# One hybrid layer: attention plus convolution, then a 32-expert routed feed-forward

A Trainium2 kernel in raw Bass, and a series of changes to it. Each change is traced through the code, then its result is given.

The kernel carries 576 token columns in five row chunks through a normalised input projection, an attention branch and a 31-tap convolution branch, an output projection added into `x`, and a router with 32 experts. Each engine has its own instruction stream, and semaphores that producers raise and consumers wait on are the order between streams. The large SBUF buffers `low`, `cw` and `big` are cut into views that later phases reuse. The experts run as 16 pairs with tiles of 64 tokens in a ring of three slots: the Pool gathers rows, the tensor engine turns and multiplies them, the scalar and vector engines apply the gate, and the Pool scatters the result. Experts with more than 64 tokens are finished by the `more` functions, which `each_further_tile` runs a number of times that it reads from `cnt`.

## The inputs

The reference program's inputs, by name, type and shape:

~~~text
x_prompt: float32 [1, 512, 1024]
x_sample: float32 [1, 32, 1024]
cache_k: float32 [1, 1, 1024, 8, 64]
cache_v: float32 [1, 1, 1024, 8, 64]
cache_conv: float32 [1, 1, 30, 512]
meta_tokens: float32 [16, 1024]
g_mix: float32 [1, 1024]
w_in: float32 [1, 1024, 2560]
conv_w: float32 [1, 31, 512]
conv_b: float32 [1, 512]
conv_ln_g: float32 [1, 512]
conv_ln_b: float32 [1, 512]
g_sb: float32 [1, 512]
w_out: float32 [1, 1024, 1024]
g_ffn: float32 [1, 1024]
w_router_group: float32 [1, 1024, 4]
b_router_group: float32 [1, 4]
w_router_expert: float32 [1, 1024, 32]
b_router_expert: float32 [1, 32]
w_expert_in: float32 [1, 32, 1024, 512]
w_expert_out: float32 [1, 32, 256, 1024]
g_final: float32 [1024]
~~~

## The kernel

This version passes the check below. Parts that the changes do not touch are left out, as marked.

~~~python
from contextlib import ExitStack
import concourse.bass as bass
from concourse import mybir
ALU = mybir.AluOpType
ACT = mybir.ActivationFunctionType
AX = mybir.AxisListType
F32 = mybir.dt.float32
BF16 = mybir.dt.bfloat16
I32 = mybir.dt.int32
U32 = mybir.dt.uint32
P = 128
D = 1024
KD = D // P
CC = 512
NI = CC // P
HEADS, HD = 8, 64
META, SEQ, TS, PAST = 16, 512, 32, 1024
TP = META + SEQ
S0 = TP + 16
COLS = S0 + TS
HALF = COLS // 2
ROWS = [P, P, P, P, COLS - 4 * P]
NC = len(ROWS)
TAPS = 31
HIST = TAPS - 1
UW = HIST + TP + HIST + TS
US = HIST + TP
EPS = 1e-6
NEG = -1.0e30
ZCLAMP = 30.0
NG, EPG, NE, FE = 4, 8, 32, 256
TILE = 64
NTILE = COLS // TILE
BIGF = 65536.0
PAIRS = NE // 2
RING = 3
LN_VAR, LN_ROOT = 4, 7
LAG = 5
WSLOTS = 6
def build(nc, x_prompt, x_sample, cache_k, cache_v, cache_conv, meta, g_mix, w_in, conv_w, conv_b,
          ln_g, ln_b, g_sb, w_out, g_ffn, w_rg, b_rg, w_re, b_re, w_ei, w_eo, g_fin,
          y_p, y_s, nk_p, nv_p, ncv_p, nk_s, nv_s, ncv_s):
    with ExitStack() as ctx:
        def sb(name, shape, dt=F32):
            return ctx.enter_context(nc.sbuf_tensor(name, shape, dt))
        def sem(name):
            return ctx.enter_context(nc.semaphore(name))
        ps = ctx.enter_context(nc.psum_tensor("ps", [P, 8, 512], F32))
        x = sb("x", [P, NC, D])
        low = sb("low", [P, 14256])
        cw = sb("cw", [P, 8192])
        big = sb("big", [P, 4 * 6144])
        lowf = low[:, :]
        ht = lowf[:, 0:4608].rearrange("p (k t) -> p k t", k=KD)
        qk = lowf[:, 4608:9216].rearrange("p (k t) -> p k t", k=KD)
        vflat = lowf[:, 9216:11776]
        v = vflat.rearrange("p (c n) -> p c n", c=NC)
        uflat = lowf[:, 11776:14256]
        u = uflat.rearrange("p (i t) -> p i t", i=NI)
        ident = sb("ident", [P, P])
        ntri = sb("ntri", [P, P])
        nones = sb("nones", [P, P])
        identb = sb("identb", [P, P], BF16)
        negb = sb("negb", [P, P], BF16)
        tril = sb("tril", [P, P], BF16)
        onesb = sb("onesb", [P, P], BF16)
        vt = sb("vt", [P, 24])
        cwt = sb("cwt", [P, NI, TAPS])
        stat = sb("stat", [P, 48])
        stat_o = sb("stat_o", [P, NC * HEADS])
        nhalf = sb("nhalf", [P, 1])
        valid = sb("valid", [P, NC])
        bias36 = sb("bias36", [P, NG + NE])
        mixt = ht
        qt = qk[:, 0:NI, :]
        kt = qk[:, NI:2 * NI, :]
        h2t = qk
        ckt = cw[:, 0:4096].rearrange("p (i s) -> p i s", i=NI)
        cv = cw[:, 4096:8192].rearrange("p (b c) -> p b c", b=8)
        wout = cw[:, :].rearrange("p (k n) -> p k n", k=8)
        def part(lo, n):
            return big[:, lo:lo + n]
        win = [part(s * 1024, 1024).rearrange("p (k n) -> p k n", k=KD) for s in range(WSLOTS)]
        wv = part(6144, 4096).rearrange("p (k n) -> p k n", k=KD)
        ckraw = part(10240, 4096).rearrange("p (b c) -> p b c", b=8)
        conv = part(14336, 4 * (UW - HIST)).rearrange("p (i t) -> p i t", i=NI)
        yc = part(16704, NI * COLS).rearrange("p (i t) -> p i t", i=NI)
        ot = part(19008, NC * CC).rearrange("p (c n) -> p c n", c=NC)
        h1 = [part(21568 + 1024 * b, 1024) for b in range(2)]
        sgm = part(23616, COLS)
        vecrow = part(24192, P)
        lnsq = part(0, NI * COLS).rearrange("p (i t) -> p i t", i=NI)
        lnv = part(12288, COLS)
        lnt = part(12864, COLS)
        lnr = part(13440, COLS)
        convrow = part(10240, CC)
        histrow = part(10752, CC)
        sq1 = part(14336, D)
        za = [part(3072 + 512 * b, 512) for b in range(3)]
        el = [part(4608 + 512 * b, 512) for b in range(3)]
        wt = [part(6144 + 512 * b, 512) for b in range(3)]
        cs = [part(7680 + 512 * b, 512) for b in range(2)]
        ko = [part(8704 + 512 * b, 512) for b in range(2)]
        co = [part(9728, 512), part(10240, 512)]
        osq = part(10752, NC * CC).rearrange("p (c n) -> p c n", c=NC)
        h2 = [vflat[:, 0:1024], uflat[:, 0:1024]]
        gff = uflat[:, 1024:2048]
        sq2 = vflat[:, 1024:2048]
        wrt = vflat[:, 2048:2048 + KD * (NG + NE)].rearrange("p (k n) -> p k n", k=KD)
        slots = [part(6144 * q, 6144) for q in range(4)] + [lowf[:, 6144 * q:6144 * q + 6144] for q in range(2)]
        wi = [t[:, 0:4096].rearrange("p (k n) -> p k n", k=KD) for t in slots]
        wo = [t[:, 4096:6144].rearrange("p (k n) -> p k n", k=2) for t in slots]
        xg = [cw[:, 1024 * b:1024 * b + 1024] for b in range(3)]
        yg = [cw[:, 3072 + 1024 * b:4096 + 1024 * b] for b in range(3)]
        rest = lowf[:, 12288:14256]
        xt = [t.rearrange("p (k t) -> p k t", k=KD) for t in (cw[:, 6144:7168], cw[:, 7168:8192], rest[:, 0:1024])]
        sil = [rest[:, 1024 + 128 * b:1152 + 128 * b].rearrange("p (k t) -> p k t", k=2) for b in range(2)]
        act2 = [rest[:, 1280 + 128 * b:1408 + 128 * b].rearrange("p (k t) -> p k t", k=2) for b in range(2)]
        tab = rest[:, 1536:1536 + 4 * PAIRS].rearrange("p (g f) -> p g f", f=4)
        idx = [rest[:, 1600 + b:1601 + b].bitcast(I32) for b in range(3)]
        oidx = [rest[:, 1604 + b:1605 + b].bitcast(I32) for b in range(3)]
        gat = [rest[:, 1608 + b:1609 + b] for b in range(3)]
        more_tab = rest[0:TILE, 1612:1616]
        fill = cw[:, 0:576]
        def rt(lo, n):
            return cw[:, 1024 + lo:1024 + lo + n]
        lg = rt(0, NC * 36).rearrange("p (c n) -> p c n", c=NC)
        lm = rt(256, NC * NE)
# ... lines 129 to 149 left out
        h2_dram = nc.dram_tensor("h2_dram", (COLS, D), F32, kind="Internal").ap()
        tab_dram = nc.dram_tensor("tab_dram", (COLS * NE, 4), F32, kind="Internal").ap()
        y_dram = nc.dram_tensor("y_dram", (2 * COLS, D), F32, kind="Internal").ap()
# ... lines 153 to 269 left out
        N_CONST = 18
# ... lines 271 to 282 left out
        NS = len(steps)
# ... lines 284 to 286 left out
        def pair_loop(eng, step, tail=0):
            for g in range(RING):
                step(g, g, 0)
            rounds = (PAIRS - tail) // RING
            with eng.Fori(1, rounds) as n:
                for s in range(RING):
                    step(n * RING + s, s, n)
            for g in range(rounds * RING, PAIRS):
                step(g, g % RING, g // RING)
        def peeled(g):
            return isinstance(g, int)
        def each_further_tile(eng, tile):
            eng.wait_ge(ent_ready, 1)
            most = eng.value_load(cnt[0:1, NE:NE + 1], min_val=0, max_val=COLS)
            with eng.If(most > TILE):
                n = eng.alloc_register("tiles")
                eng.reg_mov(n, 0)
                with eng.Fori(0, NE) as e:
                    tokens = eng.value_load(cnt[0:1, bass.ds(e, 1)], min_val=0, max_val=COLS)
                    with eng.If(tokens > TILE):
                        tiles = eng.snap((tokens + (TILE - 1)) // TILE, min_val=2, max_val=NTILE)
                        with eng.Fori(1, tiles) as t:
                            tile(eng.snap(n, min_val=0, max_val=2 * NTILE), e, t)
                            eng.reg_add(n, n, 1)
        @block.sync
        def _(sp):
# ... lines 313 to 334 left out
            for j, lo in enumerate(starts):
                if j >= WSLOTS:
                    sp.wait_ge(proj_done, j - WSLOTS + 1)
                sp.dma_start(win[j % WSLOTS], w3[:, :, lo:lo + P]).then_inc(win_loaded[j % WSLOTS], 16)
                if j == WSLOTS:
                    sp.wait_ge(small_ready, 3)
# ... lines 341 to 365 left out
            sp.wait_ge(small_stored, 16 * 8)
            sp.dma_start(wrt[:, :, 0:NG], w_rg[0].rearrange("(k p) n -> p k n", p=P)).then_inc(router_loaded, 16)
            sp.dma_start(wrt[:, :, NG:], w_re[0].rearrange("(k p) n -> p k n", p=P)).then_inc(router_loaded, 16)
            sp.dma_start(gff, g_ffn[0:1].broadcast_to([P, D])).then_inc(router_loaded, 16)
            sp.dma_start(bias36[:, 0:NG], b_rg[0:1].broadcast_to([P, NG])).then_inc(router_loaded, 16)
            sp.dma_start(bias36[:, NG:], b_re[0:1].broadcast_to([P, NE])).then_inc(router_loaded, 16)
            def load_wi(g, s, half):
                q = 2 * s + half
                if not peeled(g) or g >= RING:
                    sp.wait_ge(gu_done, (g - RING) * 2 + half + 1)
                e = bass.ds(g * 2 + half, 1)
                sp.dma_start(wi[q], w_ei[0, e].rearrange("a (k p) n -> p (a k) n", p=P)).then_inc(wi_loaded[q], 16)
            def load_wo(g, s):
                if not peeled(g) or g >= RING:
                    sp.wait_ge(y_done, g - RING + 1)
                for half in range(2):
                    q = 2 * s + half
                    e = bass.ds(g * 2 + half, 1)
                    sp.dma_start(wo[q], w_eo[0, e].rearrange("a (k p) n -> p (a k) n", p=P)).then_inc(wo_loaded[q], 16)
            load_wi(0, 0, 0)
            load_wi(0, 0, 1)
# ... lines 387 to 405 left out
            def step(g, s):
                load_wi(g, s, 0)
                load_wo(g - 1, (s - 1) % RING)
                load_wi(g, s, 1)
# ... lines 410 to 416 left out
            load_wo(PAIRS - 1, (PAIRS - 1) % RING)
            def more(n, e, t):
                sp.wait_ge(more_free, n + 1)
                sp.dma_start(more_tab, tab_dram[bass.ds(t * (TILE * NE), TILE * NE), :].rearrange(
                    "(s m) f -> s m f", m=NE)[:, bass.ds((e % 2) * PAIRS + e // 2, 1), :].rearrange(
                    "s m f -> s (m f)")).then_inc(more_loaded, 16)
                sp.dma_start(wi[0], w_ei[0, bass.ds(e, 1)].rearrange("a (k p) n -> p (a k) n", p=P)).then_inc(more_loaded, 16)
                sp.dma_start(wo[0], w_eo[0, bass.ds(e, 1)].rearrange("a (k p) n -> p (a k) n", p=P)).then_inc(more_loaded, 16)
            each_further_tile(sp, more)
            sp.wait_ge(experts_done, 1)
# ... lines 427 to 446 left out
        def _(pool):
            done = [0]
            def const(ins):
                done[0] += 1
                ins.then_inc(const_ready, 1)
            def settled():
                pool.wait_ge(const_ready, done[0])
# ... lines 454 to 466 left out
            def keep(t, op, mult, fill=0.0):
                const(pool.affine_select(out=t, in_=t, pattern=[[-mult, P]], compare_op=op, fill=fill,
                                         base=0, channel_multiplier=mult))
# ... lines 470 to 477 left out
            def root(t):
                roots[0] += 1
                pool.wait_ge(var_ready, roots[0])
                pool.tensor_tensor(t, t, nhalf[0:t.shape[0], :].broadcast_to(list(t.shape)), ALU.pow).then_inc(rstd_ready, 1)
# ... lines 482 to 516 left out
            pool.memset(fill, BIGF).then_inc(zero_ready, 1)
            pool.iota(io32, [[1, NE]], base=0, channel_multiplier=0, allow_small_or_imprecise_dtypes=True).then_inc(zero_ready, 1)
            pool.iota(ecol, [[1, PAIRS], [PAIRS, 2]], base=0, channel_multiplier=0, allow_small_or_imprecise_dtypes=True).then_inc(zero_ready, 1)
            pool.iota(io4, [[1, NG]], base=0, channel_multiplier=0, allow_small_or_imprecise_dtypes=True).then_inc(zero_ready, 1)
            pool.iota(colid, [[P, NC]], base=0, channel_multiplier=1, allow_small_or_imprecise_dtypes=True).then_inc(zero_ready, 1)
            pool.memset(lg[:, 4, :], 0.0).then_inc(zero_ready, 1)
            pool.memset(ent[0], 0.0).then_inc(zero_ready, 1)
# ... lines 524 to 540 left out
            def gather(g, s):
                if not peeled(g) or g >= RING:
                    pool.wait_ge(xg_turned, g - RING + 1)
                pool.tensor_copy(idx[s], tab[:, bass.ds(g, 1), 0:1].rearrange("p a f -> p (a f)")).then_inc(idx_ready, 1)
                pool.wait_ge(idx_ready, g + 1)
                pool.sem_inc(pool_passed, 1)
                pool.indirect_dma_start(
                    out=xg[s], out_offset=None, in_=h2_dram,
                    in_offset=bass.IndirectOffsetOnAxis(ap=idx[s].bitcast(U32), axis=0),
                    bounds_check=COLS - 1, oob_is_err=False).then_inc(gathered[s], 16)
            def gates(g, s):
                if not peeled(g) or g >= RING:
                    pool.wait_ge(yg_ready, g - RING + 1)
                pool.tensor_copy(gat[s], tab[:, bass.ds(g, 1), 2:3].rearrange("p a f -> p (a f)")).then_inc(gat_ready, 1)
            def scatter(g, s, n):
                if not peeled(g) or g >= RING:
# ... lines 557 to 559 left out
                pool.wait_ge(yg_ready, g + 1)
                pool.sem_inc(pool_passed, 1)
                pool.indirect_dma_start(
                    out=y_dram, out_offset=bass.IndirectOffsetOnAxis(ap=oidx[s].bitcast(U32), axis=0),
                    in_=yg[s], in_offset=None, bounds_check=2 * COLS - 1,
                    oob_is_err=False).then_inc(scattered[s], 16)
            def step(g, s, n):
                gather(g, s)
                gates(g - LAG + RING, (s - LAG) % RING)
                scatter(g - LAG, (s - LAG) % RING, n - 2 if s < LAG - RING else n - 1)
            for g in range(RING):
                gather(g, g)
                gates(g, g)
            for g in range(RING, LAG):
                gather(g, g % RING)
            for g in range(LAG, 3 * RING):
                step(g, g % RING, g // RING)
            with pool.Fori(3, PAIRS // RING) as n:
                for s in range(RING):
                    step(n * RING + s, s, n)
            for g in range(PAIRS // RING * RING, PAIRS):
                step(g, g % RING, g // RING)
            for g in range(PAIRS - LAG, PAIRS):
                if g + RING < PAIRS:
                    gates(g + RING, g % RING)
                scatter(g, g % RING, g // RING)
            for b in range(3):
                pool.wait_ge(scattered[b], 16 * len(range(b, PAIRS, 3)))
            def more(n, e, t):
                pool.wait_ge(more_loaded, n * 48 + 48)
                pool.sem_inc(pool_passed, 1)
                pool.tensor_copy(idx[0][0:TILE], more_tab[:, 0:1]).then_inc(more_idx, 1)
                pool.tensor_copy(oidx[0][0:TILE], more_tab[:, 1:2]).then_inc(more_idx, 1)
                pool.wait_ge(more_idx, n * 2 + 2)
                pool.sem_inc(pool_passed, 1)
                pool.indirect_dma_start(
                    out=xg[0][0:TILE], out_offset=None, in_=h2_dram,
                    in_offset=bass.IndirectOffsetOnAxis(ap=idx[0][0:TILE].bitcast(U32), axis=0),
                    bounds_check=COLS - 1, oob_is_err=False).then_inc(more_gathered, 16)
                pool.wait_ge(more_scaled, n + 1)
                pool.sem_inc(pool_passed, 1)
                pool.indirect_dma_start(
                    out=y_dram, out_offset=bass.IndirectOffsetOnAxis(ap=oidx[0][0:TILE].bitcast(U32), axis=0),
                    in_=yg[0][0:TILE], in_offset=None, bounds_check=2 * COLS - 1,
                    oob_is_err=False).then_inc(more_scattered, 16)
                pool.wait_ge(more_scattered, n * 16 + 16)
                pool.sem_inc(more_free, 1)
            pool.sem_inc(more_free, 1)
            each_further_tile(pool, more)
            pool.sem_inc(experts_done, 1)
            for c in range(NC):
                w = ROWS[c]
# ... lines 612 to 617 left out
        def _(pe):
            pe.wait_ge(const_ready, N_CONST)
            pe.wait_ge(vec_loaded, 16 * 5)
            pe.transpose(ps[:, 4, 0:24], vecrow[0:24, :], ident[0:24, 0:24]).then_inc(small_turned, 1)
            def turn_input(c):
                w = ROWS[c]
                pe.wait_ge(h_ready, c + 1)
                if c >= 2:
                    pe.wait_ge(ht_ready, c - 1)
                pt = ps[:, 2 * (c % 2):2 * (c % 2) + 2, :].rearrange("p b (k t) -> p (b k) t", t=P)
                for k in range(KD):
                    mm = pe.transpose(pt[:, k, 0:w], h1[c % 2][0:w, P * k:P * k + P], ident[0:w, 0:w])
                mm.then_inc(h_turned, 1)
            def values(c):
                if c == 0:
                    pe.wait_ge(wv_loaded, 16)
                    pe.wait_ge(small_ready, 3)
                if c >= 2:
                    pe.wait_ge(v_ready, c - 1)
                w = ROWS[c]
                pe.wait_ge(ht_ready, c + 1)
                for k in range(KD):
                    mm = pe.matmul(ps[0:w, 4 + c % 2, :], ht[:, k, P * c:P * c + w], wv[:, k, :],
                                   start=k == 0, stop=k == KD - 1)
                mm.then_inc(v_done, 1)
# ... lines 643 to 658 left out
            for j in range(16):
                pe.wait_ge(win_loaded[j % WSLOTS], 16 * (j // WSLOTS + 1))
                if 2 <= j < 10 and j % 2 == 0:
                    pe.wait_ge(sig_done, (j - 2) // 2 + 1)
# ... lines 663 to 688 left out
            def scores(s):
# ... lines 690 to 692 left out
                if "h" in st:
# ... lines 694 to 696 left out
                    pe.matmul(z[:, 0:P], identb[:, :], negb[:, :], start=False, stop=True,
                              skip_group_check=True).then_inc(z_ready, 1)
                    return
                q0, p0, (r0, r1) = st["q0"], st["p0"], st["rows"]
# ... lines 701 to 718 left out
            def reduce_later(s):
# ... lines 720 to 731 left out
                pe.matmul(z[r0:r1, 0:n], ntri[r0:r1, r0:r1], el[s % 3][r0:r1, 0:n], start=False, stop=True,
                          skip_group_check=True).then_inc(zr_ready, 1)
            def weigh(s):
                st = steps[s]
# ... lines 736 to 760 left out
            def variance():
                pe.wait_ge(devsq_ready, NI)
                for half in range(2):
                    for i in range(NI):
                        mm = pe.matmul(ps[:, 4 + half, 0:HALF], nones[:, :],
                                       lnsq[:, i, HALF * half:HALF * half + HALF],
                                       start=i == 0, stop=i == NI - 1)
                mm.then_inc(var_done, 1)
# ... lines 769 to 779 left out
            for c in range(NC):
# ... lines 781 to 783 left out
                for i in range(NI):
                    mm = pe.transpose(ps[0:w, 6 + c % 2, P * i:P * i + P], kt[:, i, P * c:P * c + w], ident[:, :])
                mm.then_inc(ko_turned, 1)
            pe.wait_ge(w_ready, NS)
            for b, lo in enumerate((US - HIST, US + TS)):
                for i in range(NI):
                    mm = pe.transpose(ps[0:HIST, b, P * i:P * i + P], u[:, i, lo:lo + HIST], ident[:, :])
                mm.then_inc(co_turned, 1)
            for c in range(NC):
# ... lines 793 to 798 left out
                for i in range(NI):
                    mm = pe.transpose(ps[:, 2 + c % 2, P * i:P * i + w], ot[0:w, c, P * i:P * i + P], ident[0:w, 0:w])
                mm.then_inc(o_turned, 1)
            pe.wait_ge(mixa_ready, NI)
# ... lines 803 to 805 left out
            def project(c):
                w = ROWS[c]
                if c >= 2:
                    pe.wait_ge(x2_ready, c - 1)
                for n in range(2):
                    for k in range(KD):
                        mm = pe.matmul(ps[0:w, 4 + 2 * (c % 2) + n, :], mixt[:, k, P * c:P * c + w],
                                       wout[:, k, 512 * n:512 * n + 512], start=k == 0, stop=k == KD - 1)
                mm.then_inc(res_done, 1)
            def turn_h2(c):
                w = ROWS[c]
                pe.wait_ge(h2_ready, c + 1)
                if c >= 1:
                    pe.wait_ge(h2t_ready, c)
                else:
                    pe.wait_ge(co_ready, 2)
                pt = ps[:, 0:2, :].rearrange("p b (k t) -> p (b k) t", t=P)
                for k in range(KD):
                    mm = pe.transpose(pt[:, k, 0:w], h2[c % 2][0:w, P * k:P * k + P], ident[0:w, 0:w])
                mm.then_inc(h2_turned, 1)
            def logits(c):
                if c == 0:
                    pe.wait_ge(router_loaded, 16 * 5)
                    pe.wait_ge(mixb_ready, NC)
                w = ROWS[c]
                pe.wait_ge(h2t_ready, c + 1)
                for k in range(KD):
                    mm = pe.matmul(ps[0:w, 2, 36 * c:36 * c + 36], h2t[:, k, P * c:P * c + w], wrt[:, k, :],
                                   start=k == 0, stop=k == KD - 1, skip_group_check=True)
                mm.then_inc(logit_done, 1)
            for c in range(NC):
                project(c)
                if c >= 2:
                    turn_h2(c - 2)
                if c >= 3:
                    logits(c - 3)
            turn_h2(3)
            logits(2)
            turn_h2(4)
            logits(3)
            logits(4)
            pe.wait_ge(picks_ready, 1)
            for c in range(NC):
                for a in range(c + 1):
                    pe.matmul(ps[:, 3, NE * c:NE * c + NE], (tril if a == c else onesb)[:, :],
                              mb[:, NE * a:NE * a + NE], start=a == 0, stop=a == c, skip_group_check=True)
            for c in range(NC):
                mm = pe.matmul(ps[:, 3, NE * NC:NE * NC + NE], onesb[:, :], mb[:, NE * c:NE * c + NE],
                               start=c == 0, stop=c == NC - 1, skip_group_check=True)
            mm.then_inc(pos_done, 1)
            def turn(g, s, n):
                pe.wait_ge(gathered[s], n * 16 + 16)
                if not peeled(g) or g >= 1:
                    pe.wait_ge(xt_ready, g)
                for k in range(KD):
                    mm = pe.transpose(ps[:, k // 4, P * (k % 4):P * (k % 4) + P], xg[s][:, P * k:P * k + P], ident[:, :])
                mm.then_inc(xg_turned, 1)
            def gate_up(g, s, n, half):
# ... lines 864 to 869 left out
                for m in range(4):
                    for k in range(KD):
                        mm = pe.matmul(ps[:, 2 + half, TILE * m:TILE * m + TILE], wi[q][:, k, P * m:P * m + P],
                                       xt[s][:, k, TILE * half:TILE * half + TILE],
                                       start=k == 0, stop=k == KD - 1, skip_group_check=True)
                mm.then_inc(gu_done, 1)
            def down(g, s, n):
                for half in range(2):
                    pe.wait_ge(wo_loaded[2 * s + half], n * 16 + 16)
                pe.wait_ge(act_ready, g * 2 + 2)
                if not peeled(g) or g >= 1:
                    pe.wait_ge(yg_ready, g)
                for m in range(2):
                    for k in range(2):
                        for half in range(2):
                            mm = pe.matmul(ps[TILE * half:TILE * half + TILE, 4 + m, :], act2[half][:, k, :],
                                           wo[2 * s + half][:, k, 512 * m:512 * m + 512], start=k == 0, stop=k == 1,
                                           skip_group_check=True)
                mm.then_inc(y_done, 1)
            def step(g, s, n):
                if not (peeled(g) and g == PAIRS - 1):
                    turn(g + 1, (s + 1) % RING, n if s + 1 < RING else n + 1)
                gate_up(g, s, n, 0)
                if not (peeled(g) and g == 0):
                    down(g - 1, (s - 1) % RING, n if s > 0 else n - 1)
                gate_up(g, s, n, 1)
            pe.wait_ge(ent_ready, 1)
            turn(0, 0, 0)
            pair_loop(pe, step, tail=1)
            down(PAIRS - 1, (PAIRS - 1) % RING, (PAIRS - 1) // RING)
            def more(n, e, t):
                pe.wait_ge(more_gathered, n * 16 + 16)
                pe.sem_inc(pe_passed, 1)
                for k in range(KD):
                    mm = pe.transpose(ps[:, k // 4, P * (k % 4):P * (k % 4) + TILE], xg[0][0:TILE, P * k:P * k + P],
                                      ident[0:TILE, 0:TILE])
                mm.then_inc(more_turned, 1)
                pe.wait_ge(more_xt, n + 1)
                pe.sem_inc(pe_passed, 1)
                for m in range(4):
                    for k in range(KD):
                        mm = pe.matmul(ps[:, 2, TILE * m:TILE * m + TILE], wi[0][:, k, P * m:P * m + P],
                                       xt[0][:, k, 0:TILE], start=k == 0, stop=k == KD - 1, skip_group_check=True)
                mm.then_inc(more_gu, 1)
                pe.wait_ge(more_act, n + 1)
                pe.sem_inc(pe_passed, 1)
                for m in range(2):
                    for k in range(2):
                        mm = pe.matmul(ps[0:TILE, 4 + m, :], act2[0][:, k, :], wo[0][:, k, 512 * m:512 * m + 512],
                                       start=k == 0, stop=k == 1)
                mm.then_inc(more_rows, 1)
            each_further_tile(pe, more)
        @block.scalar
        def _(act):
            def square_sum(out, src, acc):
                return act.activation(out, src, ACT.Square, accum_out=acc)
            def sumsq_input(c):
                w = ROWS[c]
                act.wait_ge(x_loaded[c], 32 if c in (0, 4) else 16)
                if c >= 1:
                    act.wait_ge(ssq_ready, c)
                square_sum(sq1[0:w, :], x[0:w, c, :], stat[0:w, c:c + 1]).then_inc(ssq_ready, 1)
            def copy_v(c):
                w = ROWS[c]
                act.wait_ge(v_done, c + 1)
                act.copy(v[0:w, c, :], ps[0:w, 4 + c % 2, :]).then_inc(v_ready, 1)
            act.wait_ge(small_turned, 1)
            act.copy(vt[:, :], ps[:, 4, 0:24]).then_inc(small_ready, 1)
            for c in range(NC):
                sumsq_input(c)
# ... lines 940 to 960 left out
            def weights(s):
                st = steps[s]
                (r0, r1), n = st["rows"], st["n"]
                act.wait_ge(zr_ready, s + 1)
                if s >= 3:
                    act.wait_ge(av_done, s - 2)
                act.activation(wt[s % 3][r0:r1, 0:n], ps[r0:r1, s % 4, 0:n], ACT.Exp).then_inc(w_ready, 1)
# ... lines 968 to 1001 left out
            def copy_h2t(c):
                w = ROWS[c]
                act.wait_ge(h2_turned, c + 1)
                act.copy(h2t[:, :, P * c:P * c + w],
                         ps[:, 0:2, :].rearrange("p b (k t) -> p (b k) t", t=P)[:, :, 0:w]).then_inc(h2t_ready, 1)
# ... lines 1007 to 1010 left out
                    act.wait_ge(ssq2_ready, c)
                square_sum(sq2[0:w, :], x[0:w, c, :], stat[0:w, 8 + c:9 + c]).then_inc(ssq2_ready, 1)
                if c >= 2:
                    copy_h2t(c - 2)
            copy_h2t(3)
            copy_h2t(4)
            act.wait_ge(gsub_ready, 1)
            act.activation(gex, gex, ACT.Exp).then_inc(gexp_ready, 1)
            act.wait_ge(esub_ready, 1)
            act.activation(ex, ex, ACT.Exp).then_inc(eexp_ready, 1)
            def silu(g, half):
                act.wait_ge(gu_done, g * 2 + half + 1)
                if not peeled(g) or g >= 1:
                    act.wait_ge(act_ready, g * 2 + half - 1)
                act.activation(sil[half], ps[:, 2 + half, 0:2 * TILE].rearrange("p (k t) -> p k t", k=2),
                               ACT.Silu).then_inc(sil_ready, 1)
            def gated_rows(g, s, n):
                act.wait_ge(y_done, g + 1)
                act.wait_ge(gat_ready, g + 1)
                if not peeled(g) or g >= RING:
                    act.wait_ge(scattered[s], n * 16)
                act.activation(yg[s].rearrange("p (m n) -> p m n", m=2), ps[:, 4:6, :],
                               ACT.Copy, scale=gat[s]).then_inc(yg_ready, 1)
            def step(g, s, n):
                silu(g, 0)
                if not (peeled(g) and g == 0):
                    gated_rows(g - 1, (s - 1) % RING, n if s > 0 else n - 1)
                silu(g, 1)
            pair_loop(act, step, tail=1)
            gated_rows(PAIRS - 1, (PAIRS - 1) % RING, (PAIRS - 1) // RING)
            def more(n, e, t):
                act.wait_ge(more_gu, n + 1)
                act.activation(sil[0], ps[:, 2, 0:2 * TILE].rearrange("p (k t) -> p k t", k=2), ACT.Silu).then_inc(more_sil, 1)
                act.wait_ge(more_rows, n + 1)
                act.activation(yg[0][0:TILE].rearrange("p (m n) -> p m n", m=2), ps[0:TILE, 4:6, :], ACT.Copy,
                               scale=more_tab[:, 2:3]).then_inc(more_scaled, 1)
            each_further_tile(act, more)
            for c in range(NC):
                w = ROWS[c]
# ... lines 1050 to 1054 left out
        def _(dve):
            chain = [0]
            rooted = [0]
            def halves(t):
                return t.rearrange("p (a t) -> p a t", a=2)
            def link(ins):
                chain[0] += 1
                ins.then_inc(dve_chain, 1)
                dve.wait_ge(dve_chain, chain[0])
            def rstd(dst, src, scale):
                dve.tensor_scalar(dst, src, scale, EPS, ALU.mult, ALU.add).then_inc(var_ready, 1)
                rooted[0] += 1
                dve.wait_ge(rstd_ready, rooted[0])
            def scale_input(c):
                w = ROWS[c]
                dve.wait_ge(ssq_ready, c + 1)
                rstd(stat[0:w, 24 + c:25 + c], stat[0:w, c:c + 1], 1.0 / D)
                if c >= 2:
                    dve.wait_ge(h_turned, c - 1)
                dve.tensor_scalar(h1[c % 2][0:w, :], x[0:w, c, :], stat[0:w, 24 + c:25 + c], None,
                                  ALU.mult).then_inc(h_ready, 1)
            def copy_ht(c):
                w = ROWS[c]
                dve.wait_ge(h_turned, c + 1)
                pt = ps[:, 2 * (c % 2):2 * (c % 2) + 2, :].rearrange("p b (k t) -> p (b k) t", t=P)
                dve.tensor_tensor(ht[:, :, P * c:P * c + w], pt[:, :, 0:w],
                                  vt[:, 0:KD].unsqueeze(2).broadcast_to([P, KD, w]), ALU.mult).then_inc(ht_ready, 1)
            scale_input(0)
            scale_input(1)
# ... lines 1084 to 1088 left out
            CW = UW - HIST
            def tap(i, j):
                if j == 0:
                    link(dve.tensor_scalar(conv[:, i, :], u[:, i, 0:CW], cwt[:, i, 0:1], None, ALU.mult))
                else:
                    link(dve.scalar_tensor_tensor(conv[:, i, :], u[:, i, j:j + CW], cwt[:, i, j:j + 1],
                                                  conv[:, i, :], ALU.mult, ALU.add))
                if j == TAPS - 1:
                    for dst, src in ((yc[:, i, 0:TP], conv[:, i, 0:TP]), (yc[:, i, S0:COLS], conv[:, i, US:US + TS])):
                        dve.tensor_scalar(dst, src, vt[:, 8 + i:9 + i], None, ALU.add).then_inc(yc_ready, 1)
# ... lines 1099 to 1110 left out
            def deviations():
                dve.wait_ge(mean_done, 1)
                dve.wait_ge(yc_ready, 2 * NI)
                for i in range(NI):
                    dve.scalar_tensor_tensor(halves(yc[:, i, :]), ps[:, 4:6, 0:HALF], 1.0 / CC,
                                             halves(yc[:, i, :]), ALU.mult, ALU.add).then_inc(dev_ready, 1)
            def variances():
                dve.wait_ge(var_done, 1)
                dve.tensor_scalar(halves(lnv), ps[:, 4:6, 0:HALF], -1.0 / CC, EPS, ALU.mult, ALU.add).then_inc(lnv_ready, 1)
# ... lines 1120 to 1129 left out
            def clamp(s):
                st = steps[s]
                (r0, r1), n = st["rows"], st["n"]
                dve.wait_ge(z_ready, s + 1)
                if s >= 3:
                    dve.wait_ge(el_ready, s - 2)
                dve.tensor_scalar(za[s % 3][r0:r1, 0:n], ps[r0:r1, s % 4, 0:n], ZCLAMP, None, ALU.min).then_inc(zc_ready, 1)
            def softplus(s):
                st = steps[s]
                (r0, r1), n = st["rows"], st["n"]
                dve.wait_ge(l_done, s + 1)
                if s >= 3:
                    dve.wait_ge(zr_ready, s - 2)
                    dve.wait_ge(cs_ready, sums[s - 3])
                dve.tensor_tensor(el[s % 3][r0:r1, 0:n], ps[r0:r1, s % 4, 0:n], za[s % 3][r0:r1, 0:n],
                                  ALU.max).then_inc(el_ready, 1)
            def unit_out(s):
                st = steps[s]
                if not st["last"]:
                    return
                dve.wait_ge(av_done, s + 1)
                o = ps[:, unit_bank(st["unit"]), :]
# ... lines 1152 to 1174 left out
                k = cc.stop - cc.start
                link(dve.tensor_tensor(osq[0:w, cc, :], ot[0:w, cc, :], ot[0:w, cc, :], ALU.mult))
                st8 = stat_o[0:w, q:q + k * HEADS]
                link(dve.tensor_reduce(st8, osq[0:w, cc, :].rearrange("p c (h d) -> p (c h) d", d=HD), AX.X, ALU.add))
                rstd(st8, st8, 1.0 / HD)
                o4 = ot[0:w, cc, :].rearrange("p c (h d) -> p (c h) d", d=HD)
                ins = dve.tensor_tensor(o4, o4, st8.unsqueeze(2).broadcast_to([w, k * HEADS, HD]), ALU.mult)
                q += k * HEADS
                if q < NC * HEADS:
                    link(ins)
                else:
                    ins.then_inc(onorm_ready, 1)
            for c in range(NC):
                w = ROWS[c]
                dve.wait_ge(o_turned, c + 1)
                dve.tensor_tensor(mixt[:, NI:2 * NI, P * c:P * c + w],
                                  ps[:, 2 + c % 2, :].rearrange("p (i t) -> p i t", i=NI)[:, :, 0:w],
                                  vt[:, 20:24].unsqueeze(2).broadcast_to([P, NI, w]), ALU.mult).then_inc(mixb_ready, 1)
            dve.wait_ge(router_loaded, 16 * 5)
            for c in range(NC):
                w = ROWS[c]
                dve.wait_ge(res_done, c + 1)
                dve.tensor_tensor(x[0:w, c, :].rearrange("p (a n) -> p a n", a=2), x[0:w, c, :].rearrange("p (a n) -> p a n", a=2),
                                  ps[0:w, 4 + 2 * (c % 2):6 + 2 * (c % 2), :], ALU.add).then_inc(x2_ready, 1)
                dve.wait_ge(ssq2_ready, c + 1)
                rstd(stat[0:w, 32 + c:33 + c], stat[0:w, 8 + c:9 + c], 1.0 / D)
                if c >= 2:
                    dve.wait_ge(h2_turned, c - 1)
                    dve.wait_ge(h2_stored[c % 2], 16 * (c // 2))
                dve.scalar_tensor_tensor(h2[c % 2][0:w, :], x[0:w, c, :], stat[0:w, 32 + c:33 + c], gff[0:w, :],
                                         ALU.mult, ALU.mult).then_inc(h2_ready, 1)
            def v5(k):
                return sm[:, 5 * k:5 * k + 5]
            def wide(t, n):
                return t.unsqueeze(2).broadcast_to([P, NC, n])
            def over(t, n):
                return t.unsqueeze(1).broadcast_to([P, NC, n])
            def c3(t):
                return t.rearrange("p (c n) -> p c n", c=NC)
            gmax, gsum, m1, m2, esum, e2, first, t0, t1, pg, p1, p2 = (v5(k) for k in range(12))
            dve.wait_ge(router_loaded, 16 * 5)
            dve.wait_ge(zero_ready, 8)
            dve.wait_ge(logit_done, NC)
# ... lines 1218 to 1224 left out
            def first_of(dst, src, top, iota, n, scratch):
                link(dve.tensor_tensor(c3(scratch), src, wide(top, n), ALU.is_equal))
                link(dve.scalar_tensor_tensor(c3(scratch), c3(scratch), -1000.0, over(iota, n), ALU.mult, ALU.add))
                link(dve.tensor_reduce(first, c3(scratch), AX.X, ALU.min))
                link(dve.tensor_tensor(c3(dst), c3(scratch), wide(first, n), ALU.is_equal))
# ... lines 1230 to 1275 left out
            def copy_xt(g, s):
                dve.wait_ge(xg_turned, g + 1)
                if not peeled(g) or g >= RING:
                    dve.wait_ge(gu_done, (g - RING) * 2 + 2)
                dve.tensor_copy(xt[s], ps[:, 0:2, :].rearrange("p b (k t) -> p (b k) t", t=P)).then_inc(xt_ready, 1)
            def gate_times_up(g, half):
                dve.wait_ge(sil_ready, g * 2 + half + 1)
                if not peeled(g) or g >= 1:
                    dve.wait_ge(y_done, g)
                dve.tensor_tensor(act2[half], sil[half], ps[:, 2 + half, 2 * TILE:4 * TILE].rearrange("p (k t) -> p k t", k=2),
                                  ALU.mult).then_inc(act_ready, 1)
            def step(g, s, n):
                if not (peeled(g) and g == PAIRS - 1):
                    copy_xt(g + 1, (s + 1) % RING)
                for half in range(2):
                    gate_times_up(g, half)
            dve.wait_ge(tab_loaded, 32)
            copy_xt(0, 0)
            pair_loop(dve, step, tail=1)
            def more(n, e, t):
                dve.wait_ge(more_turned, n + 1)
                dve.tensor_copy(xt[0][:, :, 0:TILE], ps[:, 0:2, :].rearrange("p b (k t) -> p (b k) t", t=P)[:, :, 0:TILE]).then_inc(more_xt, 1)
                dve.wait_ge(more_sil, n + 1)
                dve.tensor_tensor(act2[0], sil[0], ps[:, 2, 2 * TILE:4 * TILE].rearrange("p (k t) -> p k t", k=2),
                                  ALU.mult).then_inc(more_act, 1)
            each_further_tile(dve, more)
            def add_experts(c):
                w = ROWS[c]
                dve.wait_ge(y01_ready, c + 1)
                dve.tensor_tensor(x[0:w, c, :], x[0:w, c, :], y0[c][0:w, :], ALU.add).then_inc(sum_ready, 1)
            def norm_out(c):
                w = ROWS[c]
                dve.wait_ge(ssq3_ready, c + 1)
                rstd(stat[0:w, 40 + c:41 + c], stat[0:w, 16 + c:17 + c], 1.0 / D)
                dve.scalar_tensor_tensor(yo[c][0:w, :], x[0:w, c, :], stat[0:w, 40 + c:41 + c], gfn[0:w, :],
                                         ALU.mult, ALU.mult).then_inc(yo_ready, 1)
# ... lines 1312 to 1317 left out
_INS = ['x_prompt', 'x_sample', 'cache_k', 'cache_v', 'cache_conv', 'meta_tokens', 'g_mix', 'w_in',
        'conv_w', 'conv_b', 'conv_ln_g', 'conv_ln_b', 'g_sb', 'w_out', 'g_ffn', 'w_router_group',
        'b_router_group', 'w_router_expert', 'b_router_expert', 'w_expert_in', 'w_expert_out', 'g_final']
_OUTS = [(1, SEQ, D), (1, TS, D), (1, 1, TP, HEADS, HD), (1, 1, TP, HEADS, HD), (1, 1, HIST, CC),
         (1, 1, TS, HEADS, HD), (1, 1, TS, HEADS, HD), (1, 1, HIST, CC)]
def kernel(**inputs):
# ... lines 1324 to 1329 left out
    for name in _INS:
        a = _np.ascontiguousarray(inputs[name])
        arrays[f"in_{name}"] = a
        args.append(nc.dram_tensor(f"in_{name}", a.shape, _mybir.dt.from_np(a.dtype), kind="ExternalInput").ap())
    for i, shape in enumerate(_OUTS):
        args.append(nc.dram_tensor(f"out_{i}", shape, _mybir.dt.float32, kind="ExternalOutput").ap())
# ... lines 1336 to 1339 left out
~~~

## The check

Each version is built for the chip and then run in the instruction-level simulator with its race detector on. The run must end, and the outputs must be finite and agree with the reference within bounds. A version can fail by a data race (a PSUM bank conflict among them), a semaphore race, a deadlock, NaN or inf, wrong values, a read of memory that it has not written, or a refusal by the build. The simulator fills memory that was never written with NaN and refuses most reads of bytes that still belong to an earlier tile.

## Change 1, to the kernel above

~~~diff
--- before.py
+++ after.py
@@ -587,7 +587,6 @@
                 pool.wait_ge(scattered[b], 16 * len(range(b, PAIRS, 3)))
             def more(n, e, t):
                 pool.wait_ge(more_loaded, n * 48 + 48)
-                pool.sem_inc(pool_passed, 1)
                 pool.tensor_copy(idx[0][0:TILE], more_tab[:, 0:1]).then_inc(more_idx, 1)
                 pool.tensor_copy(oidx[0][0:TILE], more_tab[:, 1:2]).then_inc(more_idx, 1)
                 pool.wait_ge(more_idx, n * 2 + 2)
@@ -825,7 +824,7 @@
                 mm.then_inc(h2_turned, 1)
             def logits(c):
                 if c == 0:
-                    pe.wait_ge(router_loaded, 16 * 5)
+                    pe.wait_ge(router_loaded, 16 * 3)
                     pe.wait_ge(mixb_ready, NC)
                 w = ROWS[c]
                 pe.wait_ge(h2t_ready, c + 1)
~~~

The change removes the `pool.sem_inc(pool_passed, 1)` that follows the `more_loaded` wait in the Pool's `more`, and lowers the `router_loaded` wait in the tensor engine's `logits` from 80 to 48. Two things are to be checked: whether both transfers into `wrt` have landed in full before the first matmul of `logits` reads it, and whether nothing depends on the dropped increment of `pool_passed`.

SP puts five transfers on `router_loaded`, 16 each: two into `wrt`, one into `gff`, two into `bias36`. The vector engine runs `dve.wait_ge(router_loaded, 16 * 5)` ahead of the loop that raises `h2_ready`. The tensor engine's loop issues `project(0)` to `project(2)`, `turn_h2(0)`, `project(3)`, `turn_h2(1)` and only then `logits(0)`, and `turn_h2(0)` holds `pe.wait_ge(h2_ready, c + 1)`. So the count already stands at 80 when the lowered wait is reached. Both parts of `wrt` have landed before the first matmul of `logits`.

The dropped increment stands between `pool.wait_ge(more_loaded, n * 48 + 48)` and two copies. The five `more` functions wait only on `more_free`, `more_loaded`, `more_idx`, `more_gathered`, `more_turned`, `more_xt`, `more_gu`, `more_sil`, `more_act`, `more_rows`, `more_scaled` and `more_scattered`, all still raised as often. The tile number `n` lives only inside `each_further_tile`, and `more` runs zero times when every expert has at most 64 tokens. A fixed count elsewhere cannot rest on this increment.

Verdict: it passes the check.

Result: the version passed the check.

## Change 2, to the kernel above

~~~diff
--- before.py
+++ after.py
@@ -587,7 +587,6 @@
                 pool.wait_ge(scattered[b], 16 * len(range(b, PAIRS, 3)))
             def more(n, e, t):
                 pool.wait_ge(more_loaded, n * 48 + 48)
-                pool.sem_inc(pool_passed, 1)
                 pool.tensor_copy(idx[0][0:TILE], more_tab[:, 0:1]).then_inc(more_idx, 1)
                 pool.tensor_copy(oidx[0][0:TILE], more_tab[:, 1:2]).then_inc(more_idx, 1)
                 pool.wait_ge(more_idx, n * 2 + 2)
~~~

The change removes one increment of `pool_passed`, the one between the `more_loaded` wait and the two index copies in the Pool's `more`. Two things are to be checked: whether every wait that involves `pool_passed` is still met at the right count without that increment, and whether the copies from `more_tab` into `idx[0]` and `oidx[0]` still start only after `more_loaded` reaches its value.

In the printed lines, `pool_passed` is raised once in each gather and scatter of the 16 pairs, and per further tile three times before the change and twice after it. `each_further_tile` allocates its tile register under `with eng.If(most > TILE):`, so `more` runs zero times when no expert holds more than 64 tokens. A fixed count outside that loop cannot include the removed increment. Inside it, SP waits on `more_free`; the Pool on `more_loaded`, `more_idx`, `more_scaled` and `more_scattered`; the tensor engine on `more_gathered`, `more_xt` and `more_act`; the scalar engine on `more_gu` and `more_rows`; the vector engine on `more_turned` and `more_sil`. These counts are unchanged.

The copies now directly follow `pool.wait_ge(more_loaded, n * 48 + 48)` in the Pool's stream, in the way the `idx[s]` copy of `gather` follows its `xg_turned` wait. SP adds 48 per tile from three transfers and starts tile n only after `sp.wait_ge(more_free, n + 1)`, which the Pool raises once ahead of tile 0 and then once after each finished tile. So 48n + 48 is the full count of every transfer issued up to then, and it is reached only when all of them have landed, the one into `more_tab` included.

Verdict: it passes the check.

Result: the version passed the check.

## Change 3, on top of change 1

~~~diff
--- before.py
+++ after.py
@@ -587,6 +587,7 @@
                 pool.wait_ge(scattered[b], 16 * len(range(b, PAIRS, 3)))
             def more(n, e, t):
                 pool.wait_ge(more_loaded, n * 48 + 48)
+                pool.sem_inc(pool_passed, 1)
                 pool.tensor_copy(idx[0][0:TILE], more_tab[:, 0:1]).then_inc(more_idx, 1)
                 pool.tensor_copy(oidx[0][0:TILE], more_tab[:, 1:2]).then_inc(more_idx, 1)
                 pool.wait_ge(more_idx, n * 2 + 2)
@@ -1189,7 +1190,7 @@
                 dve.tensor_tensor(mixt[:, NI:2 * NI, P * c:P * c + w],
                                   ps[:, 2 + c % 2, :].rearrange("p (i t) -> p i t", i=NI)[:, :, 0:w],
                                   vt[:, 20:24].unsqueeze(2).broadcast_to([P, NI, w]), ALU.mult).then_inc(mixb_ready, 1)
-            dve.wait_ge(router_loaded, 16 * 5)
+            dve.wait_ge(router_loaded, 16 * 3)
             for c in range(NC):
                 w = ROWS[c]
                 dve.wait_ge(res_done, c + 1)
~~~

The change restores the `pool_passed` increment in the Pool's `more` and lowers the vector engine's `router_loaded` wait ahead of the `res_done` loop from 80 to 48. Two things are to be checked: whether `wrt` has landed in full before the tensor engine's `logits` reads it, and whether a count of 48 on `router_loaded` means that all of `gff` has landed before `h2` is computed from it.

SP issues five transfers back to back, each with `.then_inc(router_loaded, 16)`: two into `wrt`, one into `gff`, two into `bias36`. In the version it starts from, `logits` itself waits only for 48, and `wrt` was complete because the vector engine waited for 80 before raising `h2_ready`. With that wait at 48, the chain `h2_ready`, `h2_turned`, `h2t_ready` carries no more than 48, so the read of `wrt` loses its order. This second fault is met later, since `turn_h2(0)` waits for `h2_ready` ahead of `logits(0)`.

The vector engine's wait stands ahead of the `res_done` loop, which reads `gff[0:w, :]` to form `h2`. The Trainium skill's page "DMA: Bandwidth & Descriptors" states that completion is not in issue order and that transfers in flight on one semaphore fill each other's count. Any 48 of the 80 increments therefore release the wait: the first three transfers, or the last three, or both `wrt` parts and one `bias36` part with `gff` missing. The wait on `router_loaded` is a semaphore race.

Verdict: it fails with a semaphore race.

Result: the version failed with a semaphore race.

~~~text
SemaphoreRace: DVE (I-4621) waits for semaphore $118 router_loaded >= 48, which can be met by SP (I-129) (incremented it to 16), SP (I-130) (incremented it to 32), SP (I-131) (incremented it to 48) and also by SP (I-131) (incremented it to 48), SP (I-132) (incremented it to 64), SP (I-133) (incremented it to 80): on hardware the wait may pass after either.
~~~
